# A change to a kernel

A Trainium2 kernel in raw Bass. Each change is traced through the code before it is run; then its result is given, and at the end why.

## The inputs

From the reference program:

~~~python
D_MODEL = 1024
BATCH = 1
SEQ = 256
DEPTH = 2
MIX_WIDTH = D_MODEL
SSD_HEADS = 8
SSD_HEAD_DIM = 64
SSD_INNER = SSD_HEADS * SSD_HEAD_DIM
SSD_GROUPS = 2
SSD_STATE = 128
SSD_CONV = 4
SSD_CHUNK = 256
SSD_XBC = SSD_INNER + 2 * SSD_GROUPS * SSD_STATE
SC_HEADS = 4
SC_HEAD_DIM = 64
SC_WIDTH = SC_HEADS * SC_HEAD_DIM
SC_CONV = 3
NSA_HEADS = 4
NSA_HEAD_DIM = 64
NSA_WIDTH = NSA_HEADS * NSA_HEAD_DIM
NSA_KV = NSA_HEAD_DIM
CMP_BLOCK = 32
CMP_STRIDE = 16
CMP_HIDDEN = 128
SEL_BLOCK = 64
SEL_TOPK = 16
SEL_LOCAL = 2
WINDOW = 512
Q_BLOCK = 128
ROPE_THETA = 10000.0
D_FF = 2752
FFN_CONV = 3
EPS = 1e-6
NEG = -1e30
FORCE = 1e9
IN_SIZES = (SSD_INNER, SSD_XBC, SSD_HEADS, SC_WIDTH, SC_WIDTH, SC_WIDTH, NSA_WIDTH,
            NSA_KV, NSA_KV, NSA_KV, NSA_KV, NSA_KV, NSA_KV, 3 * NSA_HEADS)
N_IN = sum(IN_SIZES)
GRID_W = 64
CTX_LEN = 256
N_MIXERS = 4
N_MOD = 9
D_FF_2 = 2816
ROPE_BASE = 10000.0
ROPE_DIM = 64
NEG_INF = -1e30
MLA_HEADS = 8
MLA_Q_RANK = 512
MLA_NOPE = 128
def setup_inputs(seed=0):
    out = dict(first_inputs(seed))
    for name, value in second_inputs(seed + 1).items():
        if name != "x":
            out[name + "_2"] = value
    return out
def setup_inputs(seed=0):
    import zlib
    import numpy as np
    out = dict(_drawn_inputs(seed))
    spreads = {}
    factors = {'ssd_d': 5.875,
     'ssd_norm_w': 3.509,
     'cmp_k_pos': 8.0,
     'cmp_v_pos': 8.0,
     'ffn_norm_w': 3.17,
     'ffn_conv_b': 3.16,
     'final_norm_w': 2.776,
     'mod_b_2': 2.872,
     'norm_g_2': 8.0,
     'final_norm_g_2': 2.802,
     'mla_q_norm_2': 8.0,
     'mla_kv_norm_2': 8.0,
     'swa_sink_2': 8.0}
    for name, (base, spread) in spreads.items():
        noise = np.random.default_rng([zlib.crc32(name.encode()), seed]).standard_normal(out[name].shape)
        drawn = base * np.exp(spread * noise) if base else spread * noise
        out[name] = jnp.asarray(drawn.astype(out[name].dtype))
    for name, factor in factors.items():
        out[name] = (out[name] * factor).astype(out[name].dtype)
    return out
~~~

## The kernel

This version passes the check below. Parts that the changes do not touch are left out, as marked.

~~~python
from contextlib import ExitStack
import concourse.bass as bass
import numpy as np
from concourse import mybir
F32 = mybir.dt.float32
F32R = mybir.dt.float32r
ALU = mybir.AluOpType
ACT = mybir.ActivationFunctionType
AXX = mybir.AxisListType.X
P = 128
DM = 1024
KD = DM // P
T = 256
# ... lines 14 to 16 left out
HEADS, HDIM, GROUPS, STATE = 8, 64, 2, 128
INNER = HEADS * HDIM
XBC = INNER + 2 * GROUPS * STATE
SC = 256
FF1, FF1_TILES = 2752, 22
CMP_BLOCK, CMP_STRIDE, N_CMP = 32, 16, 15
TM = HEADS + 64 + 64 + 12
U_KCVC, U_VCKC, U_KS, U_KW, U_Q, U_SCB, U_SCC, U_SCH, U_XBC, U_Z, U_TILES = 0, 1, 2, 3, 4, 6, 8, 10, 12, 20, 24
PAD = 3
UW = PAD + T
FF2_TILES = 22
N_MOD = 9
MLA_HEADS, SWA_HEADS, SWA_KV = 8, 16, 4
RAW = 4
HALVES = 2
PANEL = 2048
# ... lines 33 to 38 stand in the diff
CHUNKS = LAYERS * N_MOD * KD
STAGES = []
for _l in range(LAYERS):
    STAGES += [(f"l{_l}_in", 13, PANEL), (f"l{_l}_out", 4, PANEL), (f"l{_l}_up", FF1_TILES, PANEL),
               (f"l{_l}_down", 2 * KD, DOWN)]
def ffn_stages(name):
    return [(name + "_up0", HALF_FF, PANEL), (name + "_down0", KD, DOWN),
            (name + "_up1", HALF_FF, PANEL), (name + "_down1", KD, DOWN)]
STAGES += ffn_stages("m0a") + [("mla_down", 4, PANEL), ("mla_o", 4, PANEL)] + ffn_stages("m0b") + ffn_stages("m1a")
STAGES += [("swa_qkv", 7, PANEL), ("swa_o", 4, PANEL), ("m1b_up", FF2_TILES, PANEL), ("m1b_down", 2 * KD, DOWN)]
WIDTH = {name: width for name, _, width in STAGES}
IN_ORDER = (0, 1, 2, 3, 7, 8, 9, 10, 11, 12, 5, 6, 4)
PAIR_W = 1536
DOWN_ORDER, PAIR_ORDER = (2, 0, 1, 3), (1, 0)
FIRST = {"mla_down": DOWN_ORDER[0:2]}
# ... lines 54 to 64 left out
for _name, _steps in ([("l0_down", [*range(0, 14, 2), 13, 15]), ("l1_in", IN_ORDER[6:9:2]), ("l1_out", range(1, 2)),
                       ("l1_down", range(0, 8, 2))]
                      + [("m0a_up0", range(HALF_FF)), ("m0a_down0", range(4)), ("m0a_up1", range(HALF_FF)),
                         ("m0b_up0", range(HALF_FF)), ("m0b_up1", range(HALF_FF)),
                         ("m1a_up0", range(HALF_FF)), ("m1a_up1", range(7))]):
# ... lines 70 to 87 left out
for _k, (_name, _n, _) in enumerate(ORDER):
# ... lines 89 to 95 left out
    out, at = {}, 0
# ... lines 97 to 100 left out
PARAMS, PARAM_W = table(
    [(f"{n}{l}", w) for l in range(LAYERS) for n, w in (
        ("attn_norm", KD), ("ffn_norm", KD), ("conv_w", 32), ("conv_b", 8), ("dt_bias", HEADS), ("a_log", HEADS),
        ("d_skip", 4), ("ssd_norm", 4), ("sc_w", 6), ("pos", CMP_BLOCK), ("k_w2", P), ("v_w2", 64),
# ... lines 105 to 112 left out
        self.at = {}
    def take(self, name, n):
        base = self.at.get(name, 0)
        self.at[name] = base + n
# ... lines 117 to 142 left out
def two_blocks(nc, xT, ctxT, params_d, consts_d, weights, out_d):
    ctx = ExitStack()
    with ctx:
        bytes_at = [nc.sbuf_base + 31 & ~31]
        def sb(name, shape, dt=F32, at=None):
            off = bytes_at[0] if at is None else at
            size = 4 * int(np.prod(shape[1:])) + 31 & ~31
            if at is None:
                bytes_at[0] += size
            assert off + size <= nc.sbuf_usable_end, name
            return nc.alloc_sbuf_tensor_at("sb_" + name, shape, dt, offset=off)
        sems = {}
        def S(name):
            if name not in sems:
                sems[name] = ctx.enter_context(nc.semaphore(name))
            return sems[name]
        raw = [sb(f"raw{s}", [P, PANEL]) for s in range(RAW)]
        w_hi = [sb(f"w_hi{s}", [P, PANEL], F32R) for s in range(HALVES)]
# ... lines 161 to 183 stand in the diff
        modT = sb("modT", [P, LAYERS * N_MOD * KD, 2])
        cond = sb("cond", [P, 2, DM])
        sq = sb("sq", [P, 2, 2 * T])
        sq_sum = sb("sq_sum", [P, 2 * T])
        eps = sb("eps", [P, 1])
        eps_squared = sb("eps_squared", [P, 1])
        first_gain = sb("first_gain", [P, KD])
        root_warm = sb("root_warm", [P, 1])
        gate_shift = sb("gate_shift", [P, 2])
        rstd = sb("rstd", [P, 2 * T])
        inv = {n: sb(f"inv{n}", [P, P]) for n in (1024, 512, 256)}
        A = bytes_at[0]
        bytes_at[0] += 12288
        sbS = sb("sbS", [P, 2, 512], at=A)
        sbP = sb("sbP", [P, 2, 512], at=A + 4096)
# ... lines 199 to 205 stand in the diff
        sil = sb("sil", [P, 2, 2 * T], at=A)
        prod = sb("prod", [P, 2 * T], at=A + 4096)
        ucv = sb("ucv", [P, 2, 2, 2 + T], at=A + 6144)
        products = sb("products", [P, DM], at=A + 6144)
        raw_end = [sb(f"raw_end_{n}", [P, RAW_W], F32R, at=A + 6144 + 2048 * i) for i, n in enumerate(("hi", "lo"))]
        cond_diag = sb("cond_diag", [P, 2, 512], at=A + 4096)
        cva = sb("cva", [P, 2, 2, T], at=H)
        raw_last = [sb(f"raw_last_{n}", [P, T], F32R, at=H + 4096 + 1024 * i) for i, n in enumerate(("hi", "lo"))]
        swS = sb("swS", [P, 2, 2, 512], at=A)
        swr = sb("swr", [P, 2, 2 * T], at=A)
        nPC = sb("nPC", [P, 2, 2, 16])
        hid_parts = sb("hid_parts", [P, P])
        pick = sb("pick", [P, 2, N_CMP])
        stat = sb("stat", [P, 2, 32])
# ... lines 220 to 223 left out
        hid = sb("hid", [P, 2, N_CMP])
        kc = sb("kc", [P, 2, N_CMP])
        vc = sb("vc", [N_CMP, 64])
# ... lines 227 to 231 left out
            at, w = CONSTS[name]
            return consts[:, at + a:at + (w if b is None else b)]
        def region(at, *shape):
            n = int(np.prod(shape))
            v = mid[:, at:at + n]
            return (v.rearrange("p (a b) -> p a b", a=shape[0]) if len(shape) == 2 else v), at + n
        ident = con("ident")
        U, at = region(0, U_TILES, UW)
        xc, at = region(at, 8, T)
        xdt, at = region(at, 2, INNER)
        yss = U[:, 0:4, PAD:UW]
        nsa_y = U[:, 4:6, PAD:UW]
        krq, at = region(at, 4, T)
        tm, at = region(at, 2, TM)
# ... lines 246 to 252 stand in the diff
            qn, at = region(at, 2, 512)
            qr, at = region(at, 512)
            qrot, at = region(at, T)
            kn, at = region(at, 2, 512)
            vv, at = region(at, 4, T)
            pairs.append((qn, qr, qrot, kn, vv))
        lat, _ = region(7 * 512 + 3840, 6, 512)
        swP = sb("swP", [P, 2, 2, 512], at=M)
        swPT = sb("swPT", [P, 2, 2, 512], at=M + 8192)
        sq_q, at = region(KD * 2 * T, 8, T)
        sq_qrot, at = region(at, 8, T)
        sq_k, at = region(at, SWA_KV, 512)
        sq_v, at = region(at, 4, T)
        def latent_low(k):
            return lat_lo[k // 3][:, k % 3, :]
        def pair_bank(p, t):
            return bank[2 + (7 * p + t) % 2]
        def rot_bank(p):
            return pair_bank(p, 6) if p else bank[5]
        def lat_unit(u):
            p, b = u // 4, u % 4
            return p, b, slice(b * P, (b + 1) * P), 512 if b < 2 else T
        def h_of(N):
            return h_wide if N > T else h_thin
        def raw_of(k, shifted=False):
# ... lines 278 to 285 stand in the diff
        def ctx_scaled(k):
            return sil[:, k % 2, k // 2 % 2 * T:k // 2 % 2 * T + T]
        def part_bank(m, s):
            return bank[6] if (m, s) == (KD - 2, 1) else bank[4] if s else bank[4 + m % 2]
        def out_bank(m):
            return bank[(0, 2, 3, 4, 5, 6, 0, 2)[m]]
        def in_bank(j):
            return bank[j % 2 if j < 10 else 0]
        halves = (slice(0, 64), slice(64, P))
        def nsa_unit(u):
            i, b = u // 2, u % 2
            return i, b, slice(b * P, (b + 1) * P), (b + 1) * P
        def swa_unit(u):
            return u // 2, u % 2, slice(u % 2 * P, (u % 2 + 1) * P), halves
        def streams(n):
# ... lines 301 to 303 left out
        def _(sp):
            for half in range(2):
                sp.dma_start(res[:, 4 * half:4 * half + 4, 0:T], xT[:, 4 * half:4 * half + 4, :]).then_inc(S(f"x_in{half}"), 16)
            sp.dma_start(params[:, :], params_d).then_inc(S("params_in"), 16)
            sp.sem_inc(S("raw_free"), RAW)
            for k, (name, n, width) in enumerate(ORDER):
# ... lines 310 to 320 left out
            sp.dma_start(out_d, normed_f[:, :, 0:T]).then_inc(S("stored"), 16)
# ... lines 322 to 339 left out
        def _(pe):
# ... lines 341 to 409 left out
            def first_panels(name, order, ready, sums):
                ws = {}
                for s in order:
                    at = slice(s * T, (s + 1) * T)
                    for n in range(2):
                        if s == order[0]:
                            ws[n] = panel(name, FIRST.get(name, (0, 1))[n])
                        for k in range(KD):
                            if n == 0:
                                ready(s, k)
                            for half in range(2):
                                last = mm3(bank[2 * n + half][:, at], cols(ws[n], (half * KD + k) * P),
                                           both(h_wide, slice(None), k, at), k == 0, k == KD - 1)
# ... lines 423 to 426 left out
            def project_by_stream(name, ready):
                b = take("res_done", KD + 2)
                sums = norm_by_stream()
                h = h_wide
# ... lines 431 to 437 left out
                                pe.wait_ge(S("res_done"), b + KD - 1)
                            elif m >= 2 and s == 0:
                                pe.wait_ge(S("res_done"), b + m - 1)
                            for k in range(KD):
                                if m == s == 0:
                                    ready(k)
                                last = mm3(o[:, at], cols(w, (t * KD + k) * P), both(h, slice(None), k, at),
                                           k == 0, k == KD - 1)
                                if s == 1 and t == 0 and k == 4:
                                    sums(0)
                            if n < KD // 2 - 1:
                                last.then_inc(S("panels_used" if t else "half_panel"), 1)
                            else:
                                last.then_inc(S("panels_used" if s and t else "part_done"), 1)
                return sums
# ... lines 453 to 459 stand in the diff
                for m in range(KD):
                    ws.append(panel(name, m))
                    if m >= 2:
                        pe.wait_ge(S("res_done"), b + m - 1)
                    for k in range(HALF_FF):
                        if m == 0 and k in (0, HALF_FF - 1):
                            pe.wait_ge(S("ff_mid"), mid_base + HALF_FF - (0 if k else 1))
                        last = tile(m, ws[m], k, slice(0, 2 * T if m < KD - 2 else T))
                    last.then_inc(S("panels_used" if m < KD - 2 else "part_done"), 1)
                for m in (KD - 2, KD - 1):
                    if m == KD - 1:
                        pe.wait_ge(S("res_done"), b + KD - 1)
                    for k in range(HALF_FF):
                        last = tile(m, ws[m], k, slice(T, 2 * T), 1)
# ... lines 474 to 477 left out
            def project(name, N, ready):
                b = take("res_done", KD)
                h = h_of(N)
                for n in range(KD // 2):
                    w = panel(name, n)
                    for t in range(2):
                        m = 2 * n + t
                        if m >= 2:
                            pe.wait_ge(S("res_done"), b + m - 1)
                        for k in range(KD):
                            if m == 0:
                                ready(k)
                            last = mm3(bank[4 + t][:, 0:N], cols(w, (t * KD + k) * P), both(h, slice(None), k),
                                       k == 0, k == KD - 1)
# ... lines 492 to 498 stand in the diff
                    m, part = n // per, n % per
                    if part == 0 and m >= 2:
                        pe.wait_ge(S("res_done"), b + m - 1)
                    for k in range(HALF_FF):
                        if n < per and k in (0, HALF_FF - 2, HALF_FF - 1):
                            pe.wait_ge(S("ff_mid"), mid_base + part * HALF_FF + (k + 1 if k else HALF_FF - 2))
                        last = mm3(bank[4 + m % 2][:, 0:N], cols(w, k * P),
                                   both(f, slice(None), part * HALF_FF + k),
                                   part == 0 and k == 0, part == per - 1 and k == HALF_FF - 1)
                    last.then_inc(S("panels_used"), 1)
            def up(name, count, N, sem, ready=None, first=0):
                b = take(sem, count)
                h = h_of(N)
                for n in range(first, count):
# ... lines 513 to 515 left out
                    for half in range(2):
                        o = bank[2 * (n % 2) + half][:, 0:N]
                        for k in range(KD):
                            if ready and n == half == 0:
                                ready(k)
                            last = mm3(o, cols(w, (half * KD + k) * P), both(h, slice(None), k), k == 0, k == KD - 1)
                    last.then_inc(S("panels_used"), 1)
                return b
            def ffn1_raw(l):
# ... lines 525 to 527 left out
                def step(n, w, half, k, start):
                    return mm3(bank[1 - n % 2][:, half * T:(half + 1) * T], cols(w, (half * KD + k) * P),
                               [x[:, 0:T] for x in raw_of(k)], start, k == KD - 1)
                for n in range(FF1_TILES):
# ... lines 532 to 534 left out
                    if n == 0:
                        for half in range(2):
                            for k in range(KD - 1):
                                ready(k)
                                step(n, w, half, k, half == k == 0)
                            if half == 0:
                                norm(KD, T, 1024)
                        ready(KD - 1)
                    for half in range(2):
                        for k in range(KD) if n else (KD - 1,):
                            last = step(n, w, half, k, k == 0)
                    last.then_inc(S("panels_used"), 1)
            def ffn2_raw(name):
                ready = split_input(T)
                b = take("ff_mid", FF2_TILES)
                def step(n, w, half, k):
                    return mm3(bank[2 * (n % 2) + half][:, 0:RAW_W], cols(w, (half * KD + k) * P),
                               [x[:, :] for x in raw_of(k, True)],
                               k == 0, k == KD - 1)
                for n in range(FF2_TILES):
# ... lines 555 to 557 left out
                    if n == 0:
                        pe.wait_ge(S("shift_split"), 1)
                        for half in range(2):
                            for k in range(KD - 1):
                                ready(k)
                                step(n, w, half, k)
                            if half == 0:
                                norm(KD, T, 1024)
                        ready(KD - 1)
                    for half in range(2):
                        for k in range(KD) if n else (KD - 1,):
                            last = step(n, w, half, k)
                    last.then_inc(S("panels_used"), 1)
                down(name + "_down", T, b)
            def ffn2_wide(name, sums, order=(0, 1)):
                first_panels(name + "_up0", order, stream_input(order), sums)
                b = up(name + "_up0", HALF_FF, 2 * T, "ff_mid", first=2)
                down(name + "_down0", 2 * T, b)
                b = up(name + "_up1", HALF_FF, 2 * T, "ff_mid")
                return down_by_stream(name + "_down1", b)
            def mixers(l):
                L = f"l{l}"
                ready = split_input(T)
                h = h_thin
# ... lines 582 to 606 left out
                for i, t in enumerate((U_KCVC, U_KS, U_Q, U_Q + 1)):
# ... lines 608 to 627 left out
                for i in range(CMP_BLOCK // 2):
                    for c in range(2):
                        rows, at = 64 * c + 32 * (i % 2), (16 * c + i) * N_CMP
                        last = mm(bank[6][rows:rows + 32, 0:P], tpos[:, at:at + 32], ws[c][:, i * P:(i + 1) * P], i < 2, i >= 14)
# ... lines 632 to 641 left out
                mm(bank[6][:, P:P + 2 * N_CMP], hid_parts[:, :], pick[:, :, :].rearrange("p c n -> p (c n)"),
# ... lines 643 to 645 left out
                mm(bank[6][:, 160:160 + N_CMP], par(f"k_w2{l}"), hid[:, 0, :], True, True)
                mm(bank[6][0:N_CMP, 192:256], hid[:, 1, :], par(f"v_w2{l}"), True, True).then_inc(S("cmp_kv"), 1)
# ... lines 648 to 663 left out
                for g in range(GROUPS):
# ... lines 665 to 669 left out
                def spread(t):
# ... lines 671 to 674 left out
                    for h2, at in enumerate((0, 32)):
# ... lines 676 to 678 left out
                def head_pair(t):
# ... lines 680 to 682 left out
                    o, p = bank[6 + t % 2], decays[t % 2]
                    for kb, to, at in ((0, slice(0, T), slice(0, T)), (1, slice(P, T), slice(T, 384))):
                        for h2, rows in enumerate(halves):
# ... lines 686 to 688 left out
                def scores(u):
# ... lines 690 to 694 left out
                    for r in range(2):
                        for h2, rows in enumerate(halves):
                            mm(bank[2 + h2][:, r * W:(r + 1) * W], krq[rows, 2 + i, qs], krq[rows, r ^ h2, 0:W], True, True)
                    mm(bank[1][:, 0:2 * N_CMP], krq[:, 2 + i, qs], kc[:, :, :].rearrange("p h n -> p (h n)"), True,
                       True).then_inc(S("nsa_scored"), 1)
                def flips(u):
# ... lines 701 to 709 left out
                    for h2 in range(2):
                        pe.wait_ge(S("nsa_probs"), 2 * (n0 + u) + h2 + 1)
                        nc.tensor.transpose(bank[6 + u % 2][0:N_CMP, (1 + h2) * P:(2 + h2) * P], nPC[:, u % 2, h2, 0:N_CMP], ident)
# ... lines 713 to 716 left out
                def product(u):
# ... lines 718 to 720 left out
                    for h2, rows in enumerate(halves):
                        mm(o[rows, 0:P], vc[:, :], nPCT[0:N_CMP, h2, :], True, False)
                    for c in range(2 * b + 2):
                        branch, kb = divmod(c, b + 1)
                        for h2, rows in enumerate(halves):
# ... lines 726 to 800 left out
            h = h_wide
# ... lines 802 to 870 left out
            def lat_scores(u):
# ... lines 872 to 879 left out
                if b < 2:
                    for h2, rows in enumerate(halves):
                        mm(bank[h2][:, 0:T], qrot[rows, q], key_rope[rows, 0:T], False, False)
                for h2, rows in enumerate(halves):
# ... lines 884 to 926 left out
            def rotate(g):
                if g >= 2:
                    pe.wait_ge(S("swa_rope"), g - 1)
                for t in range(2):
                    turn = mm(bank[6 + g % 2][:, t * T:(t + 1) * T], con("rot"),
                              sq_q[:, 2 * g + t, :] if g < 4 else sq_k[:, 2 * t, 0:T], True, True)
                turn.then_inc(S("swa_rot"), 1)
            def swa_scores(u):
# ... lines 935 to 940 left out
                for a, x in ((0, sq_qrot), (T, sq_q)):
                    for h2, rows in enumerate(heads):
# ... lines 943 to 998 left out
            def swa_products(u):
# ... lines 1000 to 1005 left out
                for c in range(4):
                    for h2, rows in enumerate(heads):
# ... lines 1008 to 1021 left out
        def _(act):
# ... lines 1023 to 1091 left out
            def enter(after, tools, shift, first=True, x_done=None, c_half=None):
                _, part, root = tools
                b = take("norm_scaled", 2 * KD)
                def tile(n):
# ... lines 1096 to 1098 left out
                    run(h_wide[0][:, k, at], normed_f[:, k, at], ACT.Identity, bias=mod(*shift, k, s)).then_inc(S("norm_high"), 1)
# ... lines 1100 to 1121 left out
            def high_input(N, shift=None, K=KD):
# ... lines 1123 to 1125 left out
                for k in range(K):
                    for s, at in streams(N):
                        n += 1
                        act.wait_ge(S("norm_scaled"), b + n)
                        if shift:
                            last = run(h[:, k, at:at + T], normed_f[:, k, at:at + T], ACT.Identity,
                                       bias=mod(*shift, k, s))
                        else:
                            last = run(h[:, k, at:at + T], normed_f[:, k, at:at + T], ACT.Copy)
# ... lines 1135 to 1153 left out
                    ahead()
                    tile(2 * n + 1)
                sweep(name, KD // 2, body, after, defer=True)
                high(after, 1)
                root()
                nc.scalar.preload_act_table(ACT.Silu)
            def project(name, N, after):
                tile = res_square(N)
                def body(n, ahead):
                    ahead()
                    tile(2 * n)
                    tile(2 * n + 1)
                sweep(name, KD // 2, body, after, defer=True)
            def ffn1(l, after):
                name = f"l{l}"
# ... lines 1169 to 1175 stand in the diff
                def ctx_square(k):
                    if k == 0:
                        act.wait_ge(S("ctx_in"), 16)
                    if k > 2:
                        act.wait_ge(S("sq_added"), ctx_adds + k - 2)
                    out = sq_sum if k == 0 else sq[:, k % 2, :]
                    run(out[:, T:2 * T], res[:, k, T:2 * T], ACT.Square).then_inc(S("norm_sq"), 1)
                def gated(n):
                    act.wait_ge(S("gate_ready"), g + n + 1)
                    run(sil[:, n % 2, 0:T], cva[:, n % 2, 0, :], ACT.Silu).then_inc(S("gate_act"), 1)
                def mid_high(n):
                    act.wait_ge(S("product_ready"), p + n + 1)
                    run(fh[:, n, :], prod[:, n % 2 * T:(n % 2 + 1) * T], ACT.Copy).then_inc(S("mid_high"), 1)
                def tile(n, ahead):
                    j = n % 2
# ... lines 1191 to 1194 left out
                    for half in range(2):
                        w, c = (params[:, w0 + 8 * n + 4 * half + i:w0 + 8 * n + 4 * half + i + 1] for i in (2, 3))
                        last = run(cva[:, j, half, :], ucv[:, j, half, 2:2 + T], ACT.Identity, scale=w, bias=c)
# ... lines 1198 to 1210 left out
            def down_to_streams(name, after):
# ... lines 1212 to 1223 left out
                def body(n, ahead):
# ... lines 1225 to 1228 left out
                    if 7 <= n < 7 + KD:
                        k = n - 7
                        act.wait_ge(S("norm_scaled"), sc + k + 1)
                        run(h_wide[0][:, k, T:2 * T], ctx_scaled(k), ACT.Identity,
# ... lines 1233 to 1242 left out
                for k in range(KD):
                    act.wait_ge(S("norm_scaled"), sc + KD + k + 1)
                    run(h_wide[0][:, k, 0:T], normed_f[:, k, 0:T], ACT.Identity,
# ... lines 1246 to 1268 left out
            def ffn2_wide(name, after, shift, **kw):
                up2(name + "_up0", HALF_FF, 2 * T, name + "_down0")
                down(name + "_down0", 2 * T, name + "_up1", last=False)
                up2(name + "_up1", HALF_FF, 2 * T, name + "_down1")
# ... lines 1273 to 1277 left out
            def mixers(l):
# ... lines 1279 to 1323 left out
                run(hid[:, :, :], bank[6][:, P:P + 2 * N_CMP].rearrange("p (c n) -> p c n", c=2),
# ... lines 1325 to 1342 left out
                def ssd_gap(t):
# ... lines 1344 to 1346 left out
                    for h2 in range(2):
                        hh, p, src = 2 * t + h2, decays[t % 2], bank[2 + 2 * (t % 2) + h2]
# ... lines 1349 to 1351 left out
                def ssd_exp(t):
                    act.wait_ge(S("ssd_gap"), d + t + 1)
                    p = decays[t % 2][:, :, :]
                    run(p, p, ACT.Exp, scale=-1.0).then_inc(S("ssd_exp"), 1)
                def exps(u):
# ... lines 1357 to 1362 left out
                    for h2 in range(2):
                        p = nPC[:, q, h2, 0:N_CMP]
                        last = run(p, p, ACT.Exp, bias=s[:, 6 + 3 * h2:7 + 3 * h2], scale=0.125)
                    last.then_inc(S("nsa_exp"), 1)
                def copies(u):
# ... lines 1368 to 1373 left out
                    run(nPCT[0:N_CMP, :, :], bank[6 + u % 2][0:N_CMP, P:3 * P].rearrange("p (h t) -> p h t", h=2),
# ... lines 1375 to 1379 left out
                def nsa_high(i):
                    act.wait_ge(S("nsa_out"), n0 + 2 * i + 2)
                    run(h_thin[0][:, 6 + i, :], nsa_y[:, i, :], ACT.Copy).then_inc(S("mix_high"), 1)
# ... lines 1383 to 1413 left out
                for i in range(2):
                    act.wait_ge(S("sc_ready"), 2 * l + i + 1)
                    run(h_thin[0][:, 4 + i, :], sct[:, i, :], ACT.Copy).then_inc(S("mix_high"), 1)
# ... lines 1417 to 1421 left out
                for k in range(4):
                    act.wait_ge(S("ssd_scaled"), high_y + k + 1)
                    run(h_thin[0][:, k, :], yss[:, k, :], ACT.Copy).then_inc(S("ssd_high"), 1)
# ... lines 1425 to 1507 left out
            def lat_high(u):
                p, _, q, _ = lat_unit(u)
                act.wait_ge(S("lat_prod"), u + 1)
                run(h_wide[0][:, 2 * p:2 * p + 2, q], bank[6 + u % 2][:, 0:T].rearrange("p (h t) -> p h t", h=2),
# ... lines 1512 to 1534 left out
            def swa_panel(n):
                panel_done("swa_qkv", n)
                if n < 4:
                    last = run(sq_q[:, 2 * n:2 * n + 2, :], bank[n % 2][:, :].rearrange("p (a t) -> p a t", a=2), ACT.Copy)
# ... lines 1539 to 1565 left out
            def swa_high(u):
                i, _, q, _ = swa_unit(u)
                act.wait_ge(S("swa_prod"), u + 1)
                run(h_thin[0][:, i, q], bank[6 + u % 2][:, 0:P], ACT.Copy).then_inc(S("swa_high"), 1)
# ... lines 1570 to 1582 left out
        def _(dve):
# ... lines 1584 to 1640 left out
            def low_input(gain, shift=None):
# ... lines 1642 to 1644 left out
                for n in range(KD + 2):
                    if n < KD:
                        V.scalar_tensor_tensor(normed_f[:, n, 0:T], res[:, n, 0:T], gain(n), rstd[:, 0:T], ALU.mult,
                                               ALU.mult).then_inc(S("norm_scaled"), 1)
                    if n >= 2:
                        k = n - 2
                        dve.wait_ge(S("norm_high"), b + k + 1)
                        input_low(normed_f[:, k, 0:T], h_thin, k, slice(0, T), shift and mod(*shift, k, 0))
                return done
            def input_low(f, h, k, at, shift):
                hi, lo = (x[:, k, at] for x in h)
                if shift is None:
                    ins = V.tensor_tensor(lo, f, hi.bitcast(F32), ALU.subtract)
                else:
                    ins = V.scalar_tensor_tensor(lo, f, shift, hi.bitcast(F32), ALU.add, ALU.subtract)
                ins.then_inc(S("norm_split"), 1)
            def enter(after, gate_of, gain, shift, landed, first=True, x_done=None, c_half=None):
# ... lines 1662 to 1672 left out
                def scaled(n):
                    s, k = divmod(n, KD)
                    at = slice(s * T, (s + 1) * T)
                    V.scalar_tensor_tensor(normed_f[:, k, at], res[:, k, at], gain(k, s), rstd[:, at], ALU.mult,
                                           ALU.mult).then_inc(S("norm_scaled"), 1)
                def split_low(n):
# ... lines 1679 to 1681 left out
                    input_low(normed_f[:, k, at], h_wide, k, at, mod(*shift, k, s))
# ... lines 1683 to 1716 left out
            def normed(K, N, src, dst, gain, sem):
# ... lines 1718 to 1721 left out
            def split(hi, lo, src):
                link(V.tensor_copy(hi, src))
                return V.tensor_tensor(lo, src, hi.bitcast(F32), ALU.subtract)
# ... lines 1725 to 1744 left out
            def down(name, N, after, gate_of=None, last=True):
                per = 2 * T // N
                def body(n, ahead):
                    if n % per == per - 1:
                        panel_done(name, n)
                        add_tile(n // per, N, gate_of)
                    ahead()
                sweep(name, KD * per, body, after, defer=last)
            def ffn1(l, after):
                name = f"l{l}"
                link(V.memset(ucv[:, :, :, 0:2], 0.0))
                cb = take("conv_begun", FF1_TILES)
                ga = take("gate_act", FF1_TILES)
                mh = take("mid_high", FF1_TILES)
# ... lines 1759 to 1765 stand in the diff
                                    ALU.mult).then_inc(S("product_ready"), 1)
                def mid_low(n):
                    dve.wait_ge(S("mid_high"), mh + n + 1)
                    V.tensor_tensor(fl[:, n, :], prod[:, n % 2 * T:(n % 2 + 1) * T], fh[:, n, :].bitcast(F32),
                                    ALU.subtract).then_inc(S("ff_mid"), 1)
                def tile(n, ahead):
                    j = n % 2
                    panel_done(name + "_up", n)
                    r = rstd[:, 0:T].unsqueeze(1).to_broadcast([P, 2, T])
                    V.tensor_tensor(ucv[:, j, :, 2:2 + T], bank[1 - j][:, :].rearrange("p (a t) -> p a t", a=2), r,
                                    ALU.mult).then_inc(S("up_evac"), 1)
                    if n >= 2:
                        mid_low(n - 2)
                    ahead()
# ... lines 1780 to 1782 left out
                    for tap in (1, 0):
                        for half in (1, 0):
                            c = cva[:, j, half, :]
                            w = params[:, w0 + 8 * n + 4 * half + tap:w0 + 8 * n + 4 * half + tap + 1]
                            ins = V.scalar_tensor_tensor(c, ucv[:, j, half, tap:tap + T], w, c, ALU.mult, ALU.add)
                            ins.then_inc(S("dve_tap" if tap or half else "gate_ready"), 1)
# ... lines 1789 to 1800 left out
            def down_to_streams(name, after):
# ... lines 1802 to 1805 left out
                def split_low(n):
                    k, at = n % KD, slice(T, 2 * T) if n < KD else slice(0, T)
                    dve.wait_ge(S("norm_high"), b + n + 1)
                    input_low(ctx_scaled(k) if n < KD else normed_f[:, k, at], h_wide, k, at, mod(0, 0, k, 1 if n < KD else 0))
# ... lines 1810 to 1831 left out
                low(after, 1)
                dve.wait_ge(S("rms_done"), c + 2)
                link(V.reciprocal(rstd[:, 0:T], rstd[:, 0:T]))
                for n in range(KD + 2):
                    if n < KD:
                        V.scalar_tensor_tensor(normed_f[:, n, 0:T], res[:, n, 0:T], first_gain[:, n:n + 1], rstd[:, 0:T],
                                               ALU.mult, ALU.mult).then_inc(S("norm_scaled"), 1)
                    if n >= 2:
                        split_low(KD + n - 2)
                dve.wait_ge(S("rms_done"), c + 3)
                link(V.reciprocal(rstd[:, T:2 * T], rstd[:, T:2 * T]))
                for k in range(KD):
                    V.scalar_tensor_tensor(res[:, k, 0:T], res[:, k, 0:T], par("final1", k, k + 1), rstd[:, T:2 * T],
                                           ALU.mult, ALU.mult).then_inc(S("final1"), 1)
                dve.wait_ge(S("final1"), KD)
# ... lines 1847 to 1853 stand in the diff
                        dve.wait_ge(S("ff_mid"), mb + n)
                    v, g = bank[2 * (n % 2) + 1][:, 0:N], sil[:, n % 2, 0:N]
                    V.tensor_tensor(prod[:, 0:N], g, v, ALU.mult)
                    link(V.tensor_tensor(fh[:, n, :], g, v, ALU.mult))
                    V.tensor_tensor(fl[:, n, :], prod[:, 0:N], fh[:, n, :].bitcast(F32),
                                    ALU.subtract).then_inc(S("ff_mid"), 1)
                    ahead()
                sweep(name, count, tile, after)
            def shift_columns(l, c):
                q = (l * N_MOD + c) * KD
                hi, lo = (x[:, :, T:RAW_W] for x in raw_in)
                link(V.tensor_copy(hi, modT[:, q:q + KD - 1, :]))
                V.tensor_tensor(lo, modT[:, q:q + KD - 1, :], hi.bitcast(F32), ALU.subtract)
                hi, lo = (x[:, T:RAW_W] for x in raw_end)
                link(V.tensor_copy(hi, modT[:, q + KD - 1, :]))
                V.tensor_tensor(lo, modT[:, q + KD - 1, :], hi.bitcast(F32), ALU.subtract).then_inc(S("shift_split"), 1)
            def project_raw(name, after, gain, gate_of=None, at=None):
# ... lines 1871 to 1873 left out
                def raw_low(k):
                    dve.wait_ge(S("norm_high"), b + k + 1)
                    hi, lo = (x[:, 0:T] for x in raw_of(k, gate_of))
                    V.scalar_tensor_tensor(lo, res[:, k, 0:T], gain(k), hi.bitcast(F32), ALU.mult,
# ... lines 1878 to 1881 left out
                    if n:
                        raw_low(2 * n - 1)
                    if n == KD // 2 - 1:
                        raw_low(2 * n)
                    panel_done(name, n)
                    add_tile(2 * n + 1, T, gate_of, at)
                    if n < KD // 2 - 1:
                        raw_low(2 * n)
                    if (name, 1) in IN_TWO_GOES and 1 <= n <= 2:
                        mod_part(name, 1, n - 1)
                    ahead()
                sweep(name, KD // 2, body, after, defer=True)
                raw_low(KD - 1)
                low(after, 1)
                rms(KD, T)
# ... lines 1897 to 1903 stand in the diff
                    if n:
                        dve.wait_ge(S("ff_mid"), mb + n)
                    gate_bank, value_bank = bank[2 * (n % 2)], bank[2 * (n % 2) + 1]
                    V.tensor_copy(gate_shift[:, n % 2:n % 2 + 1], gate_bank[:, T:T + 1])
                    V.tensor_tensor(sil[:, n % 2, T:2 * T], gate_bank[:, 0:T], rstd[:, 0:T],
                                    ALU.mult).then_inc(S("gate_scaled"), 1)
                    link(V.tensor_tensor(v, value_bank[:, 0:T], rstd[:, 0:T], ALU.mult))
                    if n == 0:
                        ahead()
                    dve.wait_ge(S("gate_act"), ga + n + 1)
                    g, shift = sil[:, n % 2, 0:T], value_bank[:, T:T + 1]
                    V.scalar_tensor_tensor(prod[:, 0:T], v, shift, g, ALU.add, ALU.mult)
                    link(V.scalar_tensor_tensor(fh[:, n, :], v, shift, g, ALU.add, ALU.mult))
                    V.tensor_tensor(fl[:, n, :], prod[:, 0:T], fh[:, n, :].bitcast(F32),
                                    ALU.subtract).then_inc(S("ff_mid"), 1)
# ... lines 1919 to 1923 left out
            def ffn2_wide(name, l, c, after, shift, **kw):
                up2(name + "_up0", HALF_FF, 2 * T, name + "_down0")
                mod_half(l, c)
                down(name + "_down0", 2 * T, name + "_up1", (l, c), last=False)
                up2(name + "_up1", HALF_FF, 2 * T, name + "_down1")
# ... lines 1929 to 1948 left out
            def mixers(l):
# ... lines 1950 to 1953 left out
                V.memset(tpos[:, CMP_BLOCK * N_CMP:], 0.0)
# ... lines 1955 to 1987 left out
                def turned(x, bank_at):
# ... lines 1989 to 1991 left out
                    rs = ropet[:, 0, :].rearrange("p (a t) -> p a t", a=2)
                    xs = ropet[:, 1, :].rearrange("p (a t) -> p a t", a=2)
# ... lines 1994 to 1999 left out
                def keys():
# ... lines 2001 to 2003 left out
                    if l == 0:
                        parts = ident.rearrange("p (c j n) -> p c j n", c=2, j=2)
                        V.memset(kc[:, :, :], 0.0)
                        V.tensor_tensor(pick[:, :, :], parts[:, :, 0, 0:N_CMP], parts[:, :, 1, 0:N_CMP], ALU.add)
                    low_rows, high_rows = halves
                    V.tensor_tensor(kvr[low_rows, :], rs[low_rows, 0, :], xs[low_rows, 0, :], ALU.add)
                    V.tensor_tensor(kvr[high_rows, 0:T - 1], rs[low_rows, 0, 1:T], xs[low_rows, 0, 1:T], ALU.add)
                    V.tensor_copy(kvv[low_rows, :], U[high_rows, U_KCVC, PAD:UW])
                    V.tensor_copy(kvv[high_rows, 0:T - 1], U[high_rows, U_KCVC, PAD + 1:UW])
# ... lines 2013 to 2015 left out
                    for c, kv in enumerate((kvr, kvv)):
                        tok = kv[:, :].rearrange("p (n j) -> p j n", j=CMP_STRIDE)
                        for half in range(2):
                            i = slice(8 * half, 8 * half + 8)
                            ps = par(f"pos{l}", 16 * c, 16 * c + 16)[:, i].unsqueeze(2).to_broadcast([P, 8, N_CMP])
                            ins = V.tensor_tensor(tpos_of[:, c, i, :], tok[:, 0:CMP_STRIDE:2, half:half + N_CMP], ps,
# ... lines 2022 to 2031 left out
                def short_conv(t):
                    cc = U[:, U_SCC + t, :]
                    w = par(f"sc_w{l}", 3 * t, 3 * t + 3)
                    o = sct[:, t, :]
# ... lines 2036 to 2040 left out
                def short_gate(t):
                    dve.wait_ge(S("in_evac"), e + 13)
                    V.tensor_tensor(sct[:, t, :], sct[:, t, :], U[:, U_SCB + t, PAD:UW], ALU.mult).then_inc(S("sc_ready"), 1)
# ... lines 2044 to 2074 left out
                for h2, rows in enumerate(halves):
                    V.tensor_copy(kc[rows, h2, :], bank[6][rows, 160:160 + N_CMP])
                V.tensor_copy(vc[:, :], bank[6][0:N_CMP, 192:256]).then_inc(S("kv_ready"), 1)
# ... lines 2078 to 2091 left out
                def maxes(u):
# ... lines 2093 to 2099 left out
                    for h2 in range(2):
                        ins = V.tensor_tensor_reduce(nPC[:, q, h2, 0:N_CMP], bank[1][:, N_CMP * h2:N_CMP * h2 + N_CMP],
                                                     cadd[:, b, 0:N_CMP], 1.0, -3e38, ALU.add, ALU.max, s[:, 3 * h2:3 * h2 + 1])
                    link(ins)
                    V.tensor_scalar(s[:, 6:12], s[:, 0:6], -0.125, None, ALU.mult).then_inc(S("nsa_max"), 1)
                def probs(u):
# ... lines 2106 to 2108 left out
                    for h2 in range(2):
                        p = nPC[:, q, h2, 0:N_CMP]
                        ins = V.tensor_tensor_reduce(p, p, keep[:, b, 0:N_CMP], 1.0, 0.0, ALU.mult, ALU.add,
# ... lines 2112 to 2117 left out
                    for h2 in range(2):
                        p = nPC[:, q, h2, 0:N_CMP]
# ... lines 2120 to 2124 left out
                def decay_scores(g):
                    dve.wait_ge(S("cb_ready"), 2 * l + g + 1)
                    V.tensor_tensor(cbT[:, g, 0:T], bank[6 + g][:, 0:T], tri[:, 0, :], ALU.mult)
                    link(V.tensor_tensor(cbT[:, g, T:384], bank[6 + g][:, T:384], tri[:, 1, P:T], ALU.mult))
                def mats(t):
                    dve.wait_ge(S("ssd_exp"), d + t + 1)
                    p = decays[t % 2][:, :, :]
                    c = cbT[:, t // 2, :].unsqueeze(1).to_broadcast([P, 2, 384])
# ... lines 2133 to 2138 left out
                def mixed_low(n):
                    src, k = (sct[:, n, :], 4 + n) if n < 2 else (nsa_y[:, n - 2, :], 4 + n)
                    dve.wait_ge(S("mix_high"), 4 * l + n + 1)
                    V.tensor_tensor(h_thin[1][:, k, :], src, h_thin[0][:, k, :].bitcast(F32),
# ... lines 2143 to 2187 left out
                for k in range(4):
                    dve.wait_ge(S("ssd_high"), y2 + k + 1)
                    V.tensor_tensor(h_thin[1][:, k, :], yss[:, k, :], h_thin[0][:, k, :].bitcast(F32),
# ... lines 2191 to 2200 left out
            for half in range(2):
                dve.wait_ge(S(f"x_in{half}"), 16)
# ... lines 2203 to 2207 left out
            normed(2, 2 * T, lambda k: lat[:, 4 + k, :], lambda k: lat[:, 4 + k, :],
# ... lines 2209 to 2212 left out
            def latent_split(k, hi, n, sem):
                dve.wait_ge(S(hi), n + 1)
# ... lines 2215 to 2250 left out
            def lat_low(u):
                p, _, q, _ = lat_unit(u)
                dve.wait_ge(S("lat_high"), u + 1)
                V.tensor_tensor(h_wide[1][:, 2 * p:2 * p + 2, q], bank[6 + u % 2][:, 0:T].rearrange("p (h t) -> p h t", h=2),
                                h_wide[0][:, 2 * p:2 * p + 2, q].bitcast(F32), ALU.subtract).then_inc(S("lat_low"), 1)
# ... lines 2256 to 2290 left out
            def swa_rope(g):
                dve.wait_ge(S("swa_rot"), g + 1)
                rot = bank[6 + g % 2][:, :].rearrange("p (a t) -> p a t", a=2)
                rope(sq_qrot[:, 2 * g:2 * g + 2, :], sq_q[:, 2 * g:2 * g + 2, :], rot, con("cos2"), con("sin2"), 2,
# ... lines 2295 to 2337 left out
            def swa_low(u):
                i, _, q, _ = swa_unit(u)
                dve.wait_ge(S("swa_high"), u + 1)
                V.tensor_tensor(h_thin[1][:, i, q], bank[6 + u % 2][:, 0:P], h_thin[0][:, i, q].bitcast(F32),
# ... lines 2342 to 2358 left out
            normed(KD, T, lambda k: res[:, k, 0:T], lambda k: normed_f[:, k, 0:T], lambda k: par("final2", k, k + 1),
                   "final_out")
def tiles_of(w):
    K, M = w.shape
    k, m = -(-K // P), -(-M // P)
    full = np.zeros((k * P, m * P), np.float32)
    full[:K, :M] = w
# ... lines 2366 to 2379 left out
def constants():
    c = np.zeros((P, CONST_W), np.float32)
    def put(name, v):
        at, w = CONSTS[name]
# ... lines 2384 to 2391 left out
    half = 32
    inv1 = f32(1.0) / (f32(10000.0) ** (np.arange(half, dtype=f32) / f32(half)))
# ... lines 2394 to 2405 left out
    end = np.arange(16) * CMP_STRIDE + CMP_BLOCK - 1
# ... lines 2407 to 2411 left out
def kernel(**inputs):
# ... lines 2413 to 2417 left out
        at, w = PARAMS[name]
# ... lines 2419 to 2426 left out
    for l in range(LAYERS):
# ... lines 2428 to 2434 left out
        w[f"l{l}_cmp"] = np.stack([a[n][l].reshape(CMP_BLOCK // 2, 2, 64, P).transpose(1, 2, 0, 3).reshape(P, PANEL)
# ... lines 2436 to 2449 left out
        put(f"pos{l}", np.concatenate([a[n][l].reshape(CMP_BLOCK // 2, 2, 64).transpose(1, 2, 0).reshape(P, -1)
# ... lines 2451 to 2456 left out
        for j, s in enumerate("ab"):
# ... lines 2458 to 2463 left out
            else:
                for part in range(2):
                    w[f"m{l}{s}_up{part}"] = gv[part * HALF_FF:(part + 1) * HALF_FF]
# ... lines 2467 to 2510 left out
~~~

## The check

Each version is built for the chip and then run in the instruction-level simulator with its race detector on. The run must end, and the outputs must be finite and agree with the reference within bounds. A version can fail by a data race, a semaphore race, a deadlock, NaN or inf, wrong values, a read of memory that it has not written, or a refusal by the build. The simulator fills memory that was never written with NaN and refuses most reads of bytes that still belong to an earlier tile.

## Change 1, to the kernel above

~~~diff
--- before.py
+++ after.py
@@ -33,6 +33,9 @@
 HALF_FF = 11
 DOWN = HALF_FF * P
 RAW_W = T + 2
+ROW_H, ROW_HX = 2 * T + 2, T + 2
+ROW_F, ROW_FX = 2 * T + 4, T + 2
+H_PART, HX_PART, F_PART = (4 * n + 31 & ~31 for n in (KD * ROW_H, KD * ROW_HX, HALF_FF * ROW_F))
 MODW = 1
 MOD_PANELS = LAYERS * N_MOD * DM // MODW
 MOD_FIRST, MOD_COUNT = {"mod": 0}, {"mod": MOD_PANELS}
@@ -161,23 +164,25 @@
         w_lo = [sb(f"w_lo{s}", [P, PANEL], F32R) for s in range(HALVES)]
         res = sb("res", [P, KD, 2 * T])
         H = bytes_at[0]
-        bytes_at[0] += 32768
-        h_wide = [sb(f"h_{n}", [P, KD, 2 * T], F32R, at=H + 16384 * i) for i, n in enumerate(("hi", "lo"))]
-        h_thin = [sb(f"hx_{n}", [P, KD, T], F32R, at=H + 8192 * i) for i, n in enumerate(("hi", "lo"))]
-        raw_in = [sb(f"raw_{n}", [P, KD - 1, RAW_W], F32R, at=H + 16384 + 7232 * i) for i, n in enumerate(("hi", "lo"))]
-        ropet = sb("ropet", [P, 2, 2 * T], at=H + 16384)
-        cbT = sb("cbT", [P, GROUPS, 384], at=H + 20480)
-        tpos = sb("tpos", [P, CMP_BLOCK * N_CMP + 20], at=H + 23552)
+        bytes_at[0] += 2 * H_PART
+        h_wide = [sb(f"h_{n}", [P, KD, ROW_H], F32R, at=H + H_PART * i)[:, :, 0:2 * T] for i, n in enumerate(("hi", "lo"))]
+        h_thin = [sb(f"hx_{n}", [P, KD, ROW_HX], F32R, at=H + HX_PART * i)[:, :, 0:T] for i, n in enumerate(("hi", "lo"))]
+        H2 = H + 2 * HX_PART
+        raw_in = [sb(f"raw_{n}", [P, KD - 1, RAW_W], F32R, at=H2 + 7232 * i) for i, n in enumerate(("hi", "lo"))]
+        ropet = sb("ropet", [P, 2, 2 * T], at=H2)
+        cbT = sb("cbT", [P, GROUPS, 384], at=H2 + 4096)
+        tpos = sb("tpos", [P, CMP_BLOCK * N_CMP + 20], at=H2 + 7168)
         tpos_of = tpos[:, 0:CMP_BLOCK * N_CMP].rearrange("p (c i n) -> p c i n", c=2, i=CMP_BLOCK // 2)
-        kvr = sb("kvr", [P, T], at=H + 25600)
-        kvv = sb("kvv", [P, T], at=H + 28672)
-        sct = sb("sct", [P, 2, T], at=H + 26624)
+        kvr = sb("kvr", [P, T], at=H2 + 9216)
+        kvv = sb("kvv", [P, T], at=H2 + 12288)
+        sct = sb("sct", [P, 2, T], at=H2 + 10240)
         M = bytes_at[0]
-        bytes_at[0] += 4 * 22 * 512
-        f_hi = sb("f_hi", [P, HALF_FF * 512], F32R, at=M)
-        f_lo = sb("f_lo", [P, HALF_FF * 512], F32R, at=M + 4 * HALF_FF * 512)
+        bytes_at[0] += 2 * F_PART
+        f_wide = [sb(f"f_{n}", [P, HALF_FF, ROW_F], F32R, at=M + F_PART * i)[:, :, 0:2 * T] for i, n in enumerate(("hi", "lo"))]
+        f_thin = [sb(f"fx_{n}", [P, 2 * HALF_FF, ROW_FX], F32R, at=M + F_PART * i)[:, :, 0:T]
+                  for i, n in enumerate(("hi", "lo"))]
         mid = sb("mid", [P, 22 * 512], at=M)
-        normed_f = sb("normed", [P, KD, 2 * T], at=M)
+        normed_f = sb("normed", [P, KD, ROW_F], at=M)[:, :, 0:2 * T]
         first_squares = sb("first_squares", [P, KD, T], at=M + 16384)
         params = sb("params", [P, PARAM_W])
         consts = sb("consts", [P, CONST_W])
@@ -199,7 +204,7 @@
         sbPT = sb("sbPT", [P, 2, 512], at=A + 8192)
         nP = sb("nP", [P, 2, 2, 512], at=A)
         nPT = sb("nPT", [P, 2, 512], at=A + 8192)
-        decays = [sb(f"decays{i}", [P, 2, 384], at=H + at) for i, at in enumerate((16384, 29696))]
+        decays = [sb(f"decays{i}", [P, 2, 384], at=H2 + at) for i, at in enumerate((0, 13312))]
         latP = sb("latP", [P, 2, 2, 512], at=A)
         latPT = sb("latPT", [P, 2, 512], at=A + 8192)
         q_scale = sb("q_scale", [P, 3, 4])
@@ -246,7 +251,7 @@
         acsT, at = region(at, T)
         nPCT, at = region(at, 2, P)
         lat_hi = sb("lat_hi", [P, 6, 512], F32R, at=M)
-        lat_lo = [sb(f"lat_lo{i}", [P, 3, 512], F32R, at=H + 16384 * i + 10240) for i in range(2)]
+        lat_lo = [sb(f"lat_lo{i}", [P, 3, 512], F32R, at=H + H_PART * (i + 1) - 3 * 4 * 512) for i in range(2)]
         key_rope, at = region(6 * 512, 512)
         pairs = []
         for _ in range(2):
@@ -278,8 +283,8 @@
             if k == KD - 1:
                 return raw_end if shifted else raw_last
             return [x[:, k, :] for x in raw_in]
-        def hidden(half, N):
-            return half[:, :].rearrange("p (n t) -> p n t", t=N)
+        def hidden(N):
+            return f_wide if N > T else f_thin
         def mod(l, c, k, s):
             q = (l * N_MOD + c) * KD + k
             return modT[:, q, s:s + 1]
@@ -453,7 +458,7 @@
             def down_by_stream(name, mid_base):
                 b = take("res_done", KD + 2)
                 sums = norm_by_stream()
-                f = [hidden(x, 2 * T) for x in (f_hi, f_lo)]
+                f = hidden(2 * T)
                 def tile(m, w, k, at, s=0):
                     return mm3(part_bank(m, s)[:, at], cols(w, k * P), both(f, slice(None), k, at), k == 0, k == HALF_FF - 1)
                 ws = []
@@ -492,7 +497,7 @@
                         last.then_inc(S("panels_used" if t else "half_panel"), 1)
             def down(name, N, mid_base):
                 b = take("res_done", KD)
-                f = [hidden(x, N) for x in (f_hi, f_lo)]
+                f = hidden(N)
                 per = 2 * T // N
                 for n in range(KD * per):
                     w = panel(name, n)
@@ -1169,7 +1174,7 @@
                 u = take("up_evac", FF1_TILES)
                 p = take("product_ready", FF1_TILES)
                 g = take("gate_ready", FF1_TILES)
-                fh = hidden(f_hi, T)
+                fh = hidden(T)[0]
                 w0 = PARAMS[f"ffn_conv{l}"][0]
                 if l == LAYERS - 1:
                     ctx_adds = take("sq_added", KD - 2)
@@ -1759,7 +1764,7 @@
                 take("ff_mid", FF1_TILES)
                 steps = take("dve_tap", 3 * FF1_TILES)
                 w0 = PARAMS[f"ffn_conv{l}"][0]
-                fh, fl = hidden(f_hi, T), hidden(f_lo, T)
+                fh, fl = hidden(T)
                 def product(n):
                     dve.wait_ge(S("gate_act"), ga + n + 1)
                     V.tensor_tensor(prod[:, n % 2 * T:(n % 2 + 1) * T], sil[:, n % 2, 0:T], cva[:, n % 2, 1, :],
@@ -1847,7 +1852,7 @@
             def up2(name, count, N, after):
                 ga = take("gate_act", count)
                 mb = take("ff_mid", count)
-                fh, fl = hidden(f_hi, N), hidden(f_lo, N)
+                fh, fl = hidden(N)
                 def tile(n, ahead):
                     dve.wait_ge(S("gate_act"), ga + n + 1)
                     if n:
@@ -1897,7 +1902,7 @@
             def ffn2_raw(name, l, c):
                 ga = take("gate_act", FF2_TILES)
                 mb = take("ff_mid", FF2_TILES)
-                fh, fl = hidden(f_hi, T), hidden(f_lo, T)
+                fh, fl = hidden(T)
                 v = prod[:, T:2 * T]
                 def tile(n, ahead):
                     panel_done(name + "_up", n)
~~~

### Trace

1. The hunks in order.
   - Constants: adds ROW_H=514, ROW_HX=258, ROW_F=516, ROW_FX=258, H_PART, HX_PART and F_PART.
   - SBUF layout: h_wide, h_thin and normed_f become padded allocations sliced to 2T or T. f_hi/f_lo become f_wide and f_thin. H2 replaces H+16384 for raw_in, ropet, cbT, tpos, kvr, sct and kvv.
   - decays move to H2+0 and H2+13312.
   - lat_lo moves to H + H_PART*(i+1) - 6144.
   - hidden(N) returns the pair of views; down_by_stream, down, ffn1 (ACT and DVE), up2 and ffn2_raw use it.
   - No semaphore, PSUM bank or engine instruction is added or removed.

2. Sizes. `4 * n + 31 & ~31` parses as (4n+31)&~31.
   - H_PART: 8*514*4 = 16448, which is 514*32.
   - HX_PART: 8*258*4 = 8256, which is 258*32.
   - F_PART: 11*516*4 = 22704, rounded to 22720. f_thin needs 22*258*4 = 22704, which also fits.
   - The constants use KD, T and HALF_FF, all defined above them.

3. Does the H area still hold its tenants? It is 2*16448 = 32896 bytes, and H2 = H+16512.
   - raw_in ends at 16512+2*7232 = 30976.
   - ropet is 0..4096 from H2, cbT to 7168, tpos (500*4 = 2000) to 9168, kvr 9216..10240, sct to 12288, kvv to 13312, decays[1] to 16384.
   - 16512+16384 = 32896, the exact end. The pairwise layout is the old one shifted by 128, and h_thin ends at 16512 where H2 begins. That fits.

4. Does the M area hold everything? It is 45440 bytes. mid is 22*512*4 = 45056. The lo half of f starts at 22720, past the hi half's 22704. sq_v ends at float 4096+2048+2048+2048+1024 = 11264, byte 45056. All inside.

5. Total space. H grows by 128 bytes and M by 384, 512 in all. PARAM_W and CONST_W are not fully printed, so the total cannot be formed. Growth is small, though the kernel is visibly large.

6. Hidden rows under normed_f. down_by_stream, after stream 0 of the last tiles, still reads `slice(T, 2 * T)` of f for k=0..10, while enter may write `normed_f[:, k, at]` with at=0:T. That is safe only if row pitches agree.
   - f_wide row k is at 2064k and normed_f row k is at 2064k, both at M.
   - k=0: writes 0..1024, reads 1024..2048. k=4: writes 8256..9280, reads 9280..10304. k=7: writes 14448..15472, reads 15472..16496. Disjoint each time.
   - Thin rows 2k are at 1032*2k = 2064k, the same grid. Choosing 516 for both preserves the separation.

7. cva at H (4096 bytes) and raw_last (H+4096..6144) sit under h_thin hi rows.
   - Row 3 now ends at 3*1032+1024 = 4120, so raw_last touches rows 3 to 5, where before it touched rows 4 and 5.
   - DVE's `raw_low(KD - 1)` comes after the sweep of the projection, whose every panel reads all eight rows. The ACT writer of the high half is left out. It needs the last residual tile, which follows the last panel. No row-level order is relied on.

8. lat_lo against h_wide. lat_lo[0] is H+10304..16448.
   - h_wide rows are at 2056k: row 4 ends 8224+2048 = 10272, row 5 is 10280..12328, row 6 is 12336..14384.
   - lat_high/lat_low write rows 2p, 2p+1. Pairs 0 and 1 write rows 0..3, ending at 8216: clear of the latents. Pair 2 writes rows 4 and 5: row 4 is clear and row 5 touches lat_lo[i] row 0 (10304..12352) only, the same latent as before. Pair 3 writes rows 6 and 7; row 6 now also clips 16 bytes of lat row 0, which pair 2 has already overwritten.
   - The same arithmetic holds for i=1. No latent becomes exposed earlier.

9. ropet at H+16512..20608 against h_wide lo: row 2 starts at 16448+4112 = 20560, a new 48-byte overlap. It matters only if ropet is used beside a live wide row 2. The printed use of ropet is in mixers, which takes h_thin. For the wide phases no use is printed, so nothing shows a conflict.

10. Fixed addresses just past normed_f. It used to end at M+16384; its last used byte is now 7*2064+2048 = 16496. first_squares stays at M+16384, so it overlaps normed_f[:, 7, 484:512].
    - The printed normed_f accesses in the first block and in down_to_streams are columns 0:T; the context stream there goes through `ctx_scaled(k)` in sil. Row 7, 0:T ends at 15472. first_squares has T columns, and its users are left out. On what is printed these do not meet.

11. sq_q is `region(KD * 2 * T, 8, T)`, byte 16384, not moved either. `swa_panel` writes `sq_q[:, 2 * n:2 * n + 2, :]` on ACT; panel 0 writes row 0, whose first 28 columns are normed_f[:, 7, 484:512].
    - Question: can panel 0 finish before DVE's `split_low(15)` reads normed_f[:, 7, T:2T]? Panel 0 yields 2 tiles of T columns, so its queries may need stream 0 only. If PE starts it with only stream 0 split, the ACT write and the DVE read need an order from other waits.
    - If PE waits for both streams, or ACT's write follows all norm_split counts, it is ordered. The PE code of swa_qkv and the tail of enter are left out, so this stays open.
    - swPT also ends at M+16384 (8192+8192), which explains sq_q's address without any need to avoid normed_f.

12. Operand legality. The views are APs with a dim-0 step of one allocated row, then the padded pitch, then step 1. `.bitcast(F32)` and slicing act on 4-byte elements, and all addresses are multiples of 4. The SBUF page's rule that partitions come from dim 0 only is kept. DMA of `normed_f[:, :, 0:T]` has a contiguous last dim. Pad columns are never read: reads go through views cut to T or 2T. mm3 gets `[:, k, 0:T]` views as before.

13. Weighing. The pitches of f and normed_f, the one place where columns of shared rows are live together, agree. The H tenants fit exactly and lat_lo is moved consistently. The riskiest new access is ACT's write of sq_q row 0 over the tail of normed_f row 7; no printed line closes it, and it would be a data race if nothing orders it against the context split. For the printed overlaps, `normed_f = sb("normed", [P, KD, ROW_F], at=M)` with f_wide's same ROW_F is the closing line. The forecast is a pass, with the sq_q race as the main rival and a space refusal behind it.

Verdict before the run: it passes the check (chance of passing: 60 in 100).

### Result

The version failed with a data race.

~~~text
RaceCondition: Single-core race (core 0)
WRITE(sb_normed_75) without proper synchronization with prior op READ(sb_mid_74) which is PE instruction #11542, but this WRITE is only synchronized with PE instructions through #11493.
Prior Instruction I-13677 :  PE Matmult wait:S[swa_evac]>=1 out=[dt.float32@bank6_set:[[512, 128], [1, 256]]] in=[dt.float32@sb_mid_74_set+4096:[[11264, 128], [1, 256]], dt.float32@sb_consts_78_set+640:[[3266, 128], [1, 128]]] start_tensor_calc=True stop_tensor_calc=True tile_size=(128, 128) tile_position=(0, 0) 
Current Instruction I-23245 : DVE TensorScalarPtr out=[dt.float32@sb_normed_75_set+3868:[[4128, 128], [1, 256]]] in=[dt.float32@sb_res_57_set+3840:[[4096, 128], [1, 256]], dt.float32@sb_modT_79_set+223:[[288, 128], [1, 1]], dt.float32@sb_rstd_88_set+256:[[512, 128], [1, 256]]] op0=AluOpType.mult reverse0=False op1=AluOpType.mult reverse1=False apply_transpose=False is_tensor_scalar_addr=False is_scalar_tensor_tensor=True is_tensor_tensor_scan=False negate_second_output=False  update:S[norm_scaled]++1
~~~

## Trying a fix

Step 11 found this overlap. The prior PE read at mid+4096 is `rotate(0)` on `sq_q` row 0; the DVE write at normed+3868 is row 7, columns T:2T, ending at 4124. They share 28 floats. `sq_q` must start past `KD * ROW_F`, and `mid` must cover the shifted tiles.

~~~diff
--- before.py
+++ after.py
@@ -182,7 +182,7 @@
         f_thin = [sb(f"fx_{n}", [P, 2 * HALF_FF, ROW_FX], F32R, at=M + F_PART * i)[:, :, 0:T]
                   for i, n in enumerate(("hi", "lo"))]
-        mid = sb("mid", [P, 22 * 512], at=M)
+        mid = sb("mid", [P, 2 * F_PART // 4], at=M)
         normed_f = sb("normed", [P, KD, ROW_F], at=M)[:, :, 0:2 * T]
-        first_squares = sb("first_squares", [P, KD, T], at=M + 16384)
+        first_squares = sb("first_squares", [P, KD, T], at=M + 4 * KD * ROW_F)
         params = sb("params", [P, PARAM_W])
         consts = sb("consts", [P, CONST_W])
@@ -265,5 +265,5 @@
         swP = sb("swP", [P, 2, 2, 512], at=M)
         swPT = sb("swPT", [P, 2, 2, 512], at=M + 8192)
-        sq_q, at = region(KD * 2 * T, 8, T)
+        sq_q, at = region(KD * ROW_F, 8, T)
         sq_qrot, at = region(at, 8, T)
         sq_k, at = region(at, SWA_KV, 512)
~~~

`sq_q` now starts at float 4128, past normed's last float 4124, so early query panels no longer meet the context stream. `sq_v` ends at 11296, inside the 11360 floats of `mid`, which fill the reserved 45440 bytes without raising the space total. `first_squares` ends at byte 24704, still inside the last U row. The main risk is a second race in a left-out use of the H area, hidden by this one. Chance of passing: 77 in 100.

The patched version passed the check.

The pass confirms that the three lines together end the race; the patched version was not run on a chip. The patch cures the fault by making the bytes disjoint, and adds no order. It keeps the padded rows whole and gives up no overlap. The move of `first_squares` was not tested alone, and no run showed a fault there. "normed's last float 4124" is off by one: the last float is 4123, and 4124 is the end. The sentence "`sq_q` must start past `KD * ROW_F`" is too strict: the patch starts it exactly there, at 4128, and any start from 4124 on is disjoint from the data of `normed_f`.

## Why change 1 failed

Two buffers in use in the same phase need disjoint bytes or an order between each write and the other's accesses. The race message gives this rule, and the Trainium skill's overview also calls unsynchronised access by independent engines a real hazard. Before the change disjoint bytes, not a semaphore, protected these lines. A chip (not run) could rotate overwritten queries.

The trace in hindsight. Step 11 reached the overlap but asked only about ACT's write against `split_low(15)`, left that open, and step 13 still forecast a pass. It did not follow the DVE write in `scaled`, whose `divmod(n, KD)` takes one stream after the other, nor PE's `rotate`.

`swa_panel` shows `bank[n % 2]` viewed as two tiles of T columns going to two query rows, so queries carry one stream only. That pointed to query work beside the second stream's scaling.

Step 11's remark that swPT's end "explains sq_q's address without any need to avoid normed_f" is false: `KD * 2 * T` is also the old size of `normed_f`. Step 13's "the one place where columns of shared rows are live together" is therefore false too. A detail of step 8, unrelated to this race, is false: wide row 5 ends at 12328, so pair 2 has not overwritten the 16 bytes of lat row 0 (12336..12352) that row 6 clips. The overlap of step 10, with `first_squares` at M+16384, is absent from the patched version, and no run named it as a fault.

To carry over. When a change widens the row pitch of a buffer that shares an arena, recompute its last used element and compare it with every neighbour placed by the old size, such as `region(KD * 2 * T, ...)`. A new overlap between buffers in use during the same phase needs an order shown for each pair of write and access, and may not be counted as safe while that order is open.
